# A change to a kernel

A Trainium2 kernel in Tile. Each change is traced through the code before it is run; then its result is given, and at the end why.

## The inputs

From the reference program:

~~~python
D_MODEL = 1024
BATCH = 1
SEQ = 2048
DEPTH = 1
DEC_BATCH = 8
DEC_SEQ = 1
PAST_LEN = 16384
PAGE_SIZE = 128
MIX_W = D_MODEL
GROUP_W = MIX_W // 2
RET_HEADS = 4
RET_DK = GROUP_W // RET_HEADS
RET_DV = GROUP_W // RET_HEADS
HG_HEADS = 4
HG_DK = GROUP_W // HG_HEADS
HG_DV = GROUP_W // HG_HEADS
N_IN_COLS = 8 * GROUP_W
CHUNK = 64
ROPE_BASE = 10000.0
NORM_EPS = 1e-6
kernel_name = "retention_hgrn2_parallel_heads_step"
_drawn_inputs = setup_inputs
def setup_inputs(seed: int = 0) -> dict:
    key = jax.random.key(seed)
    ks = jax.random.split(key, 12)
    f32 = jnp.float32
    return {
        "x_prompt": jax.random.normal(ks[0], (BATCH, SEQ, D_MODEL), f32),
        "x_sample": jax.random.normal(ks[1], (DEC_BATCH, DEC_SEQ, D_MODEL), f32),
        "state_ret": 0.3 * jax.random.normal(ks[2], (DEPTH, DEC_BATCH, RET_HEADS, RET_DK, RET_DV), f32),
        "state_hgrn": 0.3 * jax.random.normal(ks[3], (DEPTH, DEC_BATCH, HG_HEADS, HG_DK, HG_DV), f32),
        "norm_g": 1.0 + 0.01 * jax.random.normal(ks[4], (DEPTH, D_MODEL), f32),
        "w_in": jax.random.normal(ks[5], (DEPTH, D_MODEL, N_IN_COLS), f32) * D_MODEL ** -0.5,
        "ret_norm_g": 1.0 + 0.01 * jax.random.normal(ks[6], (DEPTH, GROUP_W), f32),
        "hg_norm_g": 1.0 + 0.01 * jax.random.normal(ks[7], (DEPTH, GROUP_W), f32),
        "hg_lb": 0.5 * jax.random.normal(ks[8], (DEPTH + 1, GROUP_W), f32),
        "w_out": jax.random.normal(ks[9], (DEPTH, 2 * GROUP_W, D_MODEL), f32) * (2 * GROUP_W) ** -0.5 * 0.5,
        "final_norm_g": 1.0 + 0.01 * jax.random.normal(ks[10], (D_MODEL,), f32),
    }
def setup_inputs(seed=0):
    import zlib
    import numpy as np
    out = dict(_drawn_inputs(seed))
    spreads = {}
    factors = {'norm_g': 11.37, 'ret_norm_g': 63.413, 'hg_norm_g': 62.221, 'final_norm_g': 33.311}
    for name, (base, spread) in spreads.items():
        noise = np.random.default_rng([zlib.crc32(name.encode()), seed]).standard_normal(out[name].shape)
        drawn = base * np.exp(spread * noise) if base else spread * noise
        out[name] = __import__('jax').numpy.asarray(drawn.astype(out[name].dtype))
    for name, factor in factors.items():
        out[name] = (out[name] * factor).astype(out[name].dtype)
    return out
~~~

## The kernel

This version passes the check below. Parts that the changes do not touch are left out, as marked.

~~~python
from contextlib import ExitStack
import numpy as np
import concourse.bass as bass
import concourse.tile as tile
from concourse import mybir
from concourse._compat import with_exitstack
from concourse.masks import make_identity
F32 = mybir.dt.float32
F32R = mybir.dt.float32r
U8 = mybir.dt.uint8
AF = mybir.ActivationFunctionType
ALU = mybir.AluOpType
PSUM = bass.MemoryType.PSUM
DRAM = bass.MemoryType.DRAM
P = 128
D = 1024
KT = D // P
T = 2048
HALF = T // 2
NB = 8
NH = 4
CH = HALF // P
GW = 512
EPS = 1e-6
KSCALE = P ** -0.5
GAMMA = [1.0 - 2.0 ** (-5 - h) for h in range(NH)]
LEVELS = [1, 2, 4, 8, 16, 32, 64]
SMALL = [1, 2, 4, 8, 16]
PACK = dict(gk=4, gkd=4, epsg=4, ng=8, hg_lb=8, id32=32, xs_t=64, lmask=16 * len(SMALL), causal=P)
PACK_AT = {n: sum(list(PACK.values())[:i]) for i, n in enumerate(PACK)}
PACK_W = sum(PACK.values())
# ... lines 32 to 34 left out
def step_kernel(ctx, tc, a, out):
# ... lines 36 to 38 left out
    sm = ctx.enter_context(tc.tile_pool(name="sm", bufs=2))
    xp = ctx.enter_context(tc.tile_pool(name="xp", bufs=1))
    wp = ctx.enter_context(tc.tile_pool(name="wp", bufs=3))
    rawp = ctx.enter_context(tc.tile_pool(name="rawp", bufs=6))
    edge = ctx.enter_context(tc.tile_pool(name="edge", bufs=1, side="right"))
    edge.tile([P, 120], F32, name="edge")
    ps_pj = ctx.enter_context(tc.tile_pool(name="ps_pj", bufs=2, space=PSUM))
# ... lines 46 to 52 left out
    vg_dram = [
        [[dr.tile([CH, P, GW], F32, tag=f"{x}{n}{ty}", name=f"{x}{n}{ty}") for ty in range(2)] for n in range(2)]
        for x in ("v_dram", "qg_dram", "kg_dram")
    ]
    qt_dram = dr.tile([2 * CH, P, GW], F32, tag="qt_dram", name="qt_dram")
# ... lines 58 to 60 left out
    w_sums_dram = [
        {op: dr.tile([P, 4, GW], F32, tag=f"ws{n}{op}", name=f"ws{n}{op}") for op in ("T1", "T2", "T3", "T4")}
# ... lines 63 to 92 left out
    const.tile([P, 104], F32, name="fill")
    dq, dk, df = (const.tile([P, 8, NB], F32, name=f"d{n}") for n in "qkf")
    def rsqrt_mean(dst, src, n, eps):
        pool.tensor_scalar(dst, src, 1.0 / n, eps, op0=ALU.mult, op1=ALU.add)
        pool.tensor_tensor(dst, dst, mhalf[: dst.shape[0], : dst.shape[1]], op=ALU.pow)
    def hi_lo(h, l, src):
        act.activation(h, src, AF.Copy)
        dve.tensor_tensor(l, src, h.bitcast(F32), op=ALU.subtract)
    def split(r, name):
        h = wp.tile([P, D], F32R, tag="wh", name=name + "h")
# ... lines 103 to 105 left out
    def behind(f):
        last = {}
        for i in reversed(nc.cur_bb.bb.instructions):
            if i.engine in (dve.engine, act.engine, sp.engine) and i.engine not in last:
                last[i.engine] = i
                if len(last) == 3:
                    break
        with ExitStack() as es:
            for i in last.values():
                es.enter_context(tc.issue_after(i))
            f()
    order = [(half, h) for half in range(2) for h in range(NH)]
    want = [g * NH + h for half, h in order for g in (HF, HQ)]
# ... lines 119 to 121 left out
    def w_load():
        if len(w_ready) < len(want):
            n, j = len(w_ready), want[len(w_ready)]
            if n >= 2 * NH:
                hl = tuple(wp.tile([P, D], F32R, tag="w" + t, name=f"w{n}_{t}") for t in "hl")
                for t, x in zip(hl, w_kept):
# ... lines 128 to 130 left out
            r = rawp.tile([P, D], F32, tag="raw", name=f"wr{n}")
            sp.dma_start(r, a["w_in"][j])
            w_ready.append(split(r, f"w{n}_"))
            for t, x in zip(w_ready[-1], w_kept):
                w_stores.append((x[n], t))
    def w_next(j):
        n = w_used[0]
        assert want[n] == j
        while len(w_ready) <= n:
            w_load()
        w_used[0] += 1
        while w_stores:
# ... lines 143 to 151 left out
        r = rawp.tile([P, 2, 512], F32, tag="raw", name=f"xr{blk}{kp}")
# ... lines 153 to 163 left out
    N_V = len(V_ORDER)
    vctx = ExitStack()
    vq = vctx.enter_context(tc.tile_pool(name="vq", bufs=1))
# ... lines 167 to 173 left out
    for n, op in enumerate(("B21", "B11")):
# ... lines 175 to 178 left out
    for op in ("T2", "T3", "T1", "B22", "T4"):
# ... lines 180 to 186 left out
    def bank(shape, name, at=None):
        if at is not None:
            return ((ps_pj, ps_lv)[at]).tile(shape, F32, tag=("pj", "lv")[at], name=name)
# ... lines 190 to 193 left out
    def tok_load(i):
        p = TOK[i]
        xr[i] = [rawp.tile([P, 4, 2 * P], F32, tag="raw", name=f"xr{i}{j}") for j in range(2)]
        for j, r in enumerate(xr[i]):
            src = a_dram[p] if spooled(i) else a["x_t"][p]
            sp.dma_start(r, src[:, 4 * j : 4 * j + 4])
        if spooled(i):
            sraw[i] = [rawp.tile([P, 2, 4, P], F32, tag="raw", name=f"S{n}_{i}") for n in range(2)]
            for n, r in enumerate(sraw[i]):
# ... lines 203 to 207 left out
    def slot(i):
        return (i - sum(same(n) for n in range(i + 1))) % 2
    def stats(i):
        p = V_ORDER[i]
        ms = sm.tile([P, 4], F32, tag="ms", name=f"ms{p}")
# ... lines 213 to 219 left out
        rsqrt_mean(rs_all[:, 2 * p : 2 * p + 2], ms[:, 0:2], D, EPS)
    spread_to = {}
    dgs = {}
    def spread_dg(i):
        t = vq.tile([P, GW], F32, tag="rk", name=f"dg{i}")
        dgs[i] = [t[:, :P], t[:, P : 2 * P]]
        for dg, c in zip(dgs[i], (2 * TOK[i], 2 * TOK[i] + 1)):
            dve.tensor_scalar(dg, ident, rs_all[:, c : c + 1], None, op0=ALU.mult)
    def spread(i):
        pt = ps_tr.tile([P, 2, P], F32, tag="tr", name=f"prs{i}")
        for j, dg in enumerate(dgs[i]):
# ... lines 231 to 235 left out
    def tok_ops(i):
        r0, r1 = xr[i]
        for j, r in enumerate((r0, r1)):
# ... lines 239 to 253 left out
        ta, tb = (rawp.tile([P, 2, 4, P], F32, tag="raw", name=f"S{n}_{i}") for n in range(2))
# ... lines 255 to 260 left out
        for n, t in enumerate(sraw[i]):
            sp.dma_start(s_dram[TOK[i]][n], t)
    sraw = {}
    def s_split(i, m):
        hl = split(sraw[i][m].rearrange("p s k t -> p (s k t)"), f"s{i}{m}")
        for n, op in enumerate((("S2", "S3"), ("S1", "S4"))[m]):
# ... lines 267 to 275 left out
    def v_out(n, c, ty, src):
        half, cc = divmod(c, CH)
        sp.dma_start(vg_dram[n][half][ty][cc], src)
    PRODUCTS = [("A11", "B11"), ("A12", "B21"), ("S2", "T2"), ("S3", "T3"), ("S1", "T1"), ("S4", "B22"), ("A22", "T4")]
    def three(ps, x, w, first, last, more=False):
        for n, (xx, ww) in enumerate(((x[0], w[0]), (x[0], w[1]), (x[1], w[0]))):
            pe.matmul(
                ps, xx, ww, start=(first and n == 0), stop=(last and n == 2), skip_group_check=more
            )
    CHAIN = [("A11", "B11", "a"), ("A12", "B21", "b"), ("S2", "T2", "a"), ("S1", "T1", "c"),
             ("S3", "T3", "a"), ("S4", "B22", "c"), ("A22", "T4", "a")]
    def turn(dst, src, cs, name):
        x = src.rearrange("p (h two d) -> p h two d", two=2, d=64)
        y = dst.rearrange("p (h two d) -> p h two d", two=2, d=64)
        t1, t2 = (vq.tile([P, GW], F32, tag="xn", name=f"t{n}{name}", bufs=2) for n in range(2))
# ... lines 291 to 296 left out
        dve.tensor_tensor(
            t1[:np_].rearrange("p (h d) -> p h d", d=64), src.rearrange("p (h d) -> p h d", d=64), c, op=ALU.mult
# ... lines 299 to 301 left out
        dve.tensor_tensor(dst, t1[:np_], t2[:np_], op=ALU.add)
# ... lines 303 to 306 left out
    def v_pair(i, after):
        n_set = i // N_V
        ca = 2 * TOK[i]
        box, banks = {}, {}
        def keep(tag, ps):
            box[tag] = vq.tile([P, GW], F32, tag="u2" if tag == "u2" else "s1", name=f"{tag}_{i}")
            act.activation(box[tag], ps, AF.Copy)
        def emit(c, ty, ps, plus):
            key = n_set == 2 and ty == 0
            if key:
# ... lines 317 to 321 left out
            src = o if plus else ps
            if plus == "p5":
                act.activation(o, ps, AF.Copy)
                dve.tensor_tensor(o, o, box[plus], op=ALU.add)
            elif plus:
                dve.tensor_tensor(o, ps, box[plus], op=ALU.add)
            elif not n_set:
                act.activation(o, ps, AF.Copy)
            if n_set and ty:
                sg = box[plus] if plus else o
                act.activation(sg, src, AF.Sigmoid)
                dve.tensor_tensor(o, src, sg, op=ALU.mult)
            elif n_set:
                turn(o, src, rot[i][:, c - ca], f"{i}{c}")
            if n_set == 1 and ty == 0:
                q_wait.append((c, o))
            elif not key:
                v_out(n_set, c, ty, o)
        for n, (x, w, b) in enumerate(CHAIN):
# ... lines 341 to 375 left out
    def tok_load0(i, k0):
        tag = {0: "s1", 4: "u2", 2: "rv", 6: "vo"}[k0]
        r = vq.tile([P, GW], F32, tag=tag, name=f"x0r{i}{k0}", bufs=3 if tag == "vo" else 1)
        x0r[i, k0] = r.rearrange("p (k t) -> p k t", k=2)
        sp.dma_start(x0r[i, k0], a["x_t"][V_ORDER[i], :, k0 : k0 + 2])
# ... lines 381 to 405 left out
    def w_sums(r0, r1):
# ... lines 407 to 410 left out
        return ("T2", r1[:, 1]), ("T3", r0[:, 1]), ("T1", r0[:, 0]), ("T4", r1[:, 0])
# ... lines 412 to 417 left out
            wr[kk] = rawp.tile([P, 2, GW], F32, tag="raw", name=f"wgr{n}{kk}")
# ... lines 419 to 428 left out
    def wg_decode_out(n):
        t, u = (vq.tile([NB, GW], F32, tag="vo", name=f"gd{n}{ty}", bufs=3) for ty in range(2))
        for ty, x in enumerate((t, u)):
# ... lines 432 to 437 left out
        hd = NH * (n - 1)
        sp.dma_start(dg_dram[hd : hd + NH].rearrange("u b d -> b u d"), u.rearrange("b (u d) -> b u d", d=P))
# ... lines 440 to 451 left out
    def wg_fetch(m, op):
        wg_raw[op] = []
        g_sums = w_sums_dram[m]
        if op not in g_sums:
            k0, c0 = 4 * (int(op[1]) - 1), GW * (int(op[2]) - 1)
        for n in range(2):
# ... lines 458 to 461 left out
            else:
                r = rawp.tile([P, 2, GW], F32, tag="raw", name=f"wg{m}{op}{n}")
                kk = slice(k0 + 2 * n, k0 + 2 * n + 2)
                sp.dma_start(r, a[f"w_{m}"][kk, :, c0 : c0 + GW].rearrange("k p n -> p k n"))
            wg_raw[op].append(r)
    def wg_split(op):
        h, l = Bop[op]
        for n, r in enumerate(wg_raw[op]):
            kk = slice(2 * n, 2 * n + 2)
            hi_lo(h[:, kk], l[:, kk], r)
    def decode_inputs():
        msd = sm.tile([NB, 2], F32, tag="msd", name="msd")
# ... lines 474 to 478 left out
        rsqrt_mean(rsd[:, 1:2], msd[:, 0:1], D, EPS)
        pool.tensor_scalar(rsd[:, 0:1], rsd[:, 1:2], KSCALE, None, op0=ALU.mult)
    def four(ps, x, w, first, last):
        for j in range(4):
            pe.matmul(ps[32 * j : 32 * j + x.shape[1]], x, w[:, j * 256 : j * 256 + 256], start=first, stop=last)
# ... lines 484 to 496 left out
    dgd = sm.tile([NB, NB], F32, tag="dgd", name="dgd", bufs=1)
    def decode_dg():
        dve.tensor_scalar(dgd, ident[:NB, :NB], rsd[:, 1:2], None, op0=ALU.mult)
    def decode_spread():
        pt = ps_tr.tile([P, NB], F32, tag="tr", name="prsd")
        pe.matmul(pt, ones[:NB, :], dgd, start=True, stop=True)
        rb = sm.tile([P, NB], F32, tag="rbd", name="rbd", bufs=1)
# ... lines 504 to 513 left out
    def plain_k(i, ps, c, ty, k, first, last):
        three(ps, av(i, f"A{c + 1}{k // 4 + 1}", k % 4), wv(f"B{k // 4 + 1}{ty + 1}", k % 4), first, last)
# ... lines 516 to 587 left out
    def r_begin():
        for x, tag in (("kT", "zl0"), ("rA", "zh1"), ("rS", "zl1")):
            zz[x] = abp.tile([P, GW], F32, tag=tag, name=x)
    heads = [slice(h * P, (h + 1) * P) for h in range(NH)]
    def r_load(c, x):
        rb_of[c, x] = vq.tile([P, GW], F32, tag="r" + x, name=f"r{x}{c}")
        src = qt_dram[c] if x == "q" else vg_dram["vg".index(x)][c // CH]["vg".index(x)][c % CH]
        sp.dma_start(rb_of[c, x], src)
    def r_flip(c):
        pt = ps_tr.tile([P, 4, P], F32, tag="tr", name=f"pkt{c}")
        for h, cc in enumerate(heads):
            pe.transpose(pt[:, h], rk[c][:, cc], ident)
        act.activation(zz["kT"], pt.rearrange("p a b -> p (a b)"), AF.Copy)
        for h, cc in enumerate(heads):
            act.activation(rk[c][:, cc], rk[c][:, cc], AF.Copy, scale=gkd[:, h : h + 1])
    def r_score(c):
        pa = ps_o.tile([P, 4, P], F32, tag="o", name=f"par{c}")
        for h, cc in enumerate(heads):
            pe.matmul(pa[:, h], zz["kT"][:, cc], rb_of[c, "q"][:, cc], start=True, stop=True)
        for h, cc in enumerate(heads):
            dve.scalar_tensor_tensor(zz["rA"][:, cc], pa[:, h], gk[:, h : h + 1], causal, op0=ALU.mult, op1=ALU.mult)
    def r_update(c):
        pu = ps_o.tile([P, 4, P], F32, tag="o", name=f"pur{c}")
        for h, cc in enumerate(heads):
            pe.matmul(pu[:, h], rk[c][:, cc], rb_of[c, "v"][:, cc], start=True, stop=True)
        rb_of[c, "u"] = pu
    def r_out(c):
        po = ps_o.tile([P, 4, P], F32, tag="o", name=f"por{c}")
        for h, cc in enumerate(heads):
# ... lines 617 to 620 left out
        for h, cc in enumerate(heads):
# ... lines 622 to 626 left out
        ms = sm.tile([P, 4], F32, tag="oms", name=f"omr{c}")
        for h, cc in enumerate(heads):
# ... lines 629 to 631 left out
        for h, cc in enumerate(heads):
# ... lines 633 to 636 left out
    def r_turn(c):
        o = rb_of[c, "o"]
        pt = ps_tr.tile([P, 4, P], F32, tag="tr", name=f"potr{c}")
        for h, cc in enumerate(heads):
            pe.transpose(pt[:, h], o[:, cc], ident)
        for h, cc in enumerate(heads):
# ... lines 643 to 646 left out
    def r_last():
        sf = vq.tile([P, GW], F32, tag="vo", name="sf", bufs=3)
        for h, cc in enumerate(heads):
# ... lines 650 to 653 left out
    def r_steps(p):
        ca, cb = 2 * p, 2 * p - 1
        cb = min(cb, 2 * N_V - 1)
        at = {}
        def put(n, *f):
            at.setdefault(n, []).extend(f)
# ... lines 660 to 673 left out
        return at
    n_tok = len(TOK)
    SPLIT_AT = 3
    for i in range(2, n_tok):
        after = {n: [] for n in range(7)}
# ... lines 679 to 702 left out
        if i + 2 < n_tok and not same(i + 2):
            at = 5 if i % N_V > 2 and i < 2 * N_V else 2
            if same(i + 1):
                at = 6
            after[at] += [lambda i=i: tok_load(i + 2)]
# ... lines 708 to 714 left out
        if m < 3:
# ... lines 716 to 718 left out
            if j == 7:
                after[0] += [lambda m=m: wg_decode_out(m)]
                for n, (_, op, _) in enumerate(CHAIN):
                    after[n] = [lambda m=m, op=op: wg_fetch(m, op)] + after[n]
        if i >= N_V - 1 and j in (7, 0) and i < n_tok - 1:
            for n, (_, op, _) in enumerate(CHAIN):
# ... lines 725 to 735 left out
    pools = {}
    def scan_pools():
        vctx.close()
        pools["ep"] = ectx.enter_context(tc.tile_pool(name="ep", bufs=1, side="right"))
        pools["vp"] = ctx.enter_context(tc.tile_pool(name="vp", bufs=12))
        pools["tp"] = ctx.enter_context(tc.tile_pool(name="tp", bufs=4))
        up = pools["up"] = rctx.enter_context(tc.tile_pool(name="up", bufs=1))
        pools["A"] = up.tile([P, CH, P], F32, tag="Ah", name="Ah")
        dve.memset(pools["A"], 0.0)
        pools["S"] = [up.tile([P, P], F32, tag=f"S{u}", name=f"S{u}") for u in range(NH)]
# ... lines 746 to 749 left out
    def seg_steps(w, half, seg, name, evac):
        t0, n, blk, b0 = seg
        box = {}
        def step(part):
            if part == 0:
                box["ps"] = ps_pj.tile([P, n], F32, tag="pj", name=f"pj{name}_{t0}")
# ... lines 756 to 758 left out
            ps = box["ps"]
            for k in range(part * 2, part * 2 + 2):
                kk = slice(k * P, (k + 1) * P)
                for i, (ww, x) in enumerate(((wh, xh), (wh, xl), (wl, xh))):
# ... lines 763 to 766 left out
        return [(n / 400, lambda p=p: step(p)) for p in range(4)] + [(0, lambda: evac(t0, n, box["ps"]))]
    def w_load_ahead():
        while len(w_ready) < min(w_used[0] + AHEAD, len(want)):
            w_load()
    def sub_steps(half, j, name, evac, seg_list=None):
        box = []
        def w():
            if not box:
                box.append(w_next(j))
            return box[0]
        return [seg_steps(w, half, seg, name, evac) for seg in SEGS[half]]
    def values(n, half, ty, h, g):
        v = pools["vp"].tile([P, 4, P], F32, tag="v", name=f"v{n}{half}{ty}{h}{g}")
        sp.dma_start(v, vg_dram[n][half][ty][4 * g : 4 * g + 4, :, h * P : (h + 1) * P].rearrange("c t d -> t c d"))
        return v
    def hgrn_proj(half, h):
        name = f"h{half}{h}"
        u = {}
        def alloc():
            if not u:
                for x, n, b in (("f", HALF + NB, 1), ("k", HALF + NB, 2), ("q", HALF + NB, 1), ("qt", HALF, 2)):
                    u[x] = pools["ep"].tile([P, n], F32, tag=f"u{x}", name=f"{x}{name}", bufs=b)
            return u
        def evac_f(t0, n, ps):
            f, k = alloc()["f"], u["k"]
            tt = slice(t0, t0 + n)
            xr = pools["tp"].tile([P, 512], F32, tag="tmp", name=f"fx{name}{t0}")
            sg = pools["tp"].tile([P, 512], F32, tag="tmp", name=f"fs{name}{t0}")
            act.activation(sg[:, :n], ps, AF.Sigmoid)
            act.activation(xr[:, :n], ps, AF.Sigmoid, scale=-1.0)
            act.activation(f[:, tt], sg[:, :n], AF.Identity, scale=lb1[:, h : h + 1], bias=lb[:, h : h + 1])
            act.activation(k[:, tt], xr[:, :n], AF.Copy, scale=lb1[:, h : h + 1])
        def evac_q(t0, n, ps):
            f, q, qt = (alloc()[x] for x in ("f", "q", "qt"))
            tt = slice(t0, t0 + n)
            sg = pools["tp"].tile([P, 512], F32, tag="tmp", name=f"qs{name}{t0}")
            act.activation(sg[:, :n], ps, AF.Sigmoid)
            dve.tensor_tensor(q[:, tt], ps, sg[:, :n], op=ALU.mult)
            m = min(t0 + n, HALF)
            dve.tensor_tensor(qt[:, t0:m], q[:, t0:m], f[:, t0:m], op=ALU.mult)
        steps = [
            sub_steps(half, HF * NH + h, "f" + name, evac_f),
# ... lines 809 to 817 stand in the diff
                c = 4 * g + j
                pe.transpose(pt[:, j], kT[:, c * P : (c + 1) * P], ident)
# ... lines 820 to 841 stand in the diff
            ms = sm.tile([P, 4], F32, tag="oms", name=f"oms{name}{g}")
            for j in range(4):
                jk = pools["tp"].tile([P, P], F32, tag="jk", name=f"jk{name}{g}{j}", bufs=1)
                act.activation(jk, po[:, j], AF.Square, accum_out=ms[:, j : j + 1])
            rs = sm.tile([P, 4], F32, tag="ors", name=f"ors{name}{g}")
            rsqrt_mean(rs, ms, P, eps)
            ob[g] = pools["tp"].tile([P, 4, P], F32, tag="ob", name=f"ob{name}{g}", bufs=2)
            for j in range(4):
                dve.scalar_tensor_tensor(
                    ob[g][:, j], po[:, j], rs[:, j : j + 1], gcol(4 * g + j), op0=ALU.mult, op1=ALU.mult
                )
        def tr(g):
            pt = ps_tr.tile([P, 4, P], F32, tag="tr", name=f"pot{name}{g}")
            for j in range(4):
                pe.transpose(pt[:, j], ob[g][:, j], ident)
            ot = pools["tp"].tile([P, 512], F32, tag="ot", name=f"ot{name}{g}", bufs=2)
            act.activation(ot, pt.rearrange("p a b -> p (a b)"), AF.Copy, scale=ng[:, hd : hd + 1])
            pool.dma_start(
                o_dram[hd, :, half * HALF + g * 512 : half * HALF + (g + 1) * 512], ot
            )
        return dict(k0=lambda: kt(0), k1=lambda: kt(1), u0=lambda: uu(0), u1=lambda: uu(1),
                    o0=lambda: oo(0), o1=lambda: oo(1), t0=lambda: tr(0), t1=lambda: tr(1))
# ... lines 864 to 868 left out
    def keep_state(half, hd, name):
        if half == 0:
            return None
        old = sm.tile([P, P], F32, tag="old", name=f"old{name}", bufs=1)
        dve.tensor_copy(old, pools["S"][hd - NH])
        return old
    def hgrn_rec(half, h, u):
        name = f"h{half}{h}"
        hd = NH + h
        f, k, q, qt = u["f"], u["k"], u["q"], u["qt"]
        A = pools["A"]
        box = {}
        vcol, gcol = (lambda c, n=n: box[n, c // 4][:, c % 4] for n in "vg")
        def load():
            for g in range(2):
                box["v", g], box["g", g] = values(0, half, 1, h, g), values(2, half, 1, h, g)
        def views(b):
            return (
                qt.rearrange("p (n two b) -> p n two b", two=2, b=b),
                k[:, :HALF].rearrange("p (n two b) -> p n two b", two=2, b=b),
            )
        def spans(li):
            if li == 0:
                return f[:, :HALF]
            at = HALF - (HALF >> (li - 1))
            return box["fp"][:, at : at + (HALF >> li)]
        def products():
            box["fp"] = pools["ep"].tile([P, HALF], F32, tag="fp", name=f"fp{name}")
# ... lines 897 to 902 stand in the diff
            nb = HALF // (2 * b)
            two = spans(li).rearrange("p (n two) -> p n two", two=2)
            dve.tensor_tensor(
                kv[:, :, 0, :], kv[:, :, 0, :], two[:, :, 1:2].to_broadcast([P, nb, b]), op=ALU.mult
            )
            dve.tensor_tensor(
                qv[:, :, 1, :], qv[:, :, 1, :], two[:, :, 0:1].to_broadcast([P, nb, b]), op=ALU.mult
            )
        def keep(li):
            b = LEVELS[li]
            ss = pools["ep"].tile([P, 3 * 512], F32, tag="kept", name=f"kept{name}{li}")
            act.activation(ss[:, 512:], k[:, :HALF], AF.Copy)
            act.activation(
                ss[:, :512].rearrange("p (n b) -> p n b", b=b), views(b)[0][:, :, 1, :], AF.Copy
            )
            box["kept"] = ss
            update(li)
        def small(dst, li, ss=None):
            b = LEVELS[li]
            m = 32 // (2 * b)
            for c in range(CH):
                for i in range(4):
                    at = c * P + 32 * i
                    if ss is None:
                        kk = k[:, at : at + 32]
                        n0 = (c * 4 + i) * m
                        qq = views(b)[0][:, n0 : n0 + m, 1, :]
                    else:
                        kk = ss[:, 512 + at : 512 + at + 32]
                        qq = ss[:, at // 2 : at // 2 + 16]
                    pe.matmul(dst[32 * i : 32 * i + 32, c], kk, qq, start=True, stop=True)
        def put(src, li):
            b = LEVELS[li]
            m = 32 // (2 * b)
            mk = lmask[:, li * 16 : (li + 1) * 16].rearrange("p (n b) -> p n b", b=b)
            dve.copy_predicated(
                box["Ab"].rearrange("p c (n two b) -> p c n two b", two=2, b=b)[:, :, :, 1, :],
                mk.unsqueeze(1).to_broadcast([P, CH, m, b]),
                src.rearrange("p c (n b) -> p c n b", b=b),
            )
        def scores0():
            box["Ab"] = pools["up"].tile([P, CH, 32], F32, tag="Ab", name=f"Ab{name}")
            pa = ps_lv.tile([P, 2, CH, 32], F32, tag="lv", name=f"pa{name}")
            pd, p0 = pa[:, 0], pa[:, 1, :, :16]
            for c in range(CH):
# ... lines 948 to 950 left out
            small(p0, 0)
            update(0)
            products()
            dve.tensor_tensor(
                box["Ab"], pd, id32.unsqueeze(1).to_broadcast([P, CH, 32]), op=ALU.mult
            )
            put(p0, 0)
            keep(1)
        def scores(li):
            pl = ps_lv.tile([P, 2, CH, 16], F32, tag="lv", name=f"pl{name}{li}")
            small(pl[:, 0], li, box["kept"])
            small(pl[:, 1], li + 1)
            update(li + 1)
            put(pl[:, 0], li)
            put(pl[:, 1], li + 1)
            keep(li + 2)
        def scores3():
            p5 = ps_lv.tile([P, CH, 32], F32, tag="lv", name=f"pl{name}5")
            p6 = ps_lv.tile([64, CH, 64], F32, tag="lv", name=f"pl{name}6")
            ss = box["kept"]
            for c in range(CH):
                for i in range(2):
                    at = c * P + 64 * i
                    pe.matmul(
                        p5[64 * i : 64 * i + 32, c], ss[:, 512 + at : 512 + at + 32],
                        ss[:, at // 2 : at // 2 + 32], start=True, stop=True,
                    )
            for c in range(CH):
                pe.matmul(
                    p6[:, c], k[:, c * P : c * P + 64], qt[:, c * P + 64 : (c + 1) * P],
                    start=True, stop=True,
                )
            update(6)
            for i in (0, 64):
                act.activation(A[i : i + 32, :, i + 32 : i + 64], p5[i : i + 32], AF.Copy)
            act.activation(A[0:64, :, 64:128], p6, AF.Copy)
# ... lines 987 to 1006 stand in the diff
    t_dram = {
        (x, n): dr.tile([P, 2, 4, GW], F32, tag=f"t{x}{n}", name=f"t_dram{x}{n}") for x in "hl" for n in range(2)
    }
    traw = {}
    def t_load_raw(k):
        traw[k] = [rawp.tile([P, 2, GW], F32, tag="raw", name=f"wot{k}{n}") for n in range(3)]
        for n in range(2):
            sp.dma_start(
                traw[k][n].rearrange("p a b -> p (a b)"), a["w_out"][(k + 4 * n) * P : (k + 4 * n + 1) * P, :]
            )
    def t_sum(k, n):
        ra, rb, t = traw[k]
# ... lines 1019 to 1026 left out
    def t_spool(k, n):
        ra, rb, t = traw[k]
        for x, y in zip("hl", split((t, ra)[n].rearrange("p a b -> p (a b)"), f"wos{k}{n}")):
            pool.dma_start(t_dram[x, n][:, :, k], y.bitcast(F32).rearrange("p (a b) -> p a b", a=2))
    dec = {}
    def d_load(hd):
        ty, h = divmod(hd, NH)
        S = rawp.tile([P, NB, P], F32, tag="raw", name=f"dS{hd}")
        vb = rawp.tile([P, NB, P], F32, tag="raw", name=f"dv{hd}")
        sp.dma_start(S, (a["state_ret"], a["state_hgrn"])[ty][0, :, h].rearrange("b d v -> d b v"))
        sp.dma_start(vb, vd_dram[ty, :, h * P : (h + 1) * P].partition_broadcast(P))
        dec["l", hd] = (S, vb)
    def d_mul(hd, n):
        ty, h = divmod(hd, NH)
        S, vb = dec["l", hd]
        if n == 0:
            kd = dk[:, hd].unsqueeze(2).to_broadcast([P, NB, P])
            dve.tensor_tensor(vb, vb, kd, op=ALU.mult)
        elif ty == 1:
            fd = df[:, hd].unsqueeze(2).to_broadcast([P, NB, P])
            dve.tensor_tensor(S, S, fd, op=ALU.mult)
    def d_add(hd):
        ty, h = divmod(hd, NH)
        S, vb = dec["l", hd]
# ... lines 1051 to 1053 left out
            dve.tensor_tensor(S, S, vb, op=ALU.add)
        if hd == 0:
            dec["q"] = pools["up"].tile([P, 8, 32], F32, tag="dqp", name="dqp")
            dve.tensor_copy(dec["q"][:, :, 8:32], zero.unsqueeze(1).to_broadcast([P, 8, 24]))
            dve.tensor_copy(dec["q"][:, :, 0:8], dq)
    def d_mm(hd):
        S, vb = dec["l", hd]
        ty, h = divmod(hd, NH)
        sp.dma_start(out[("new_ret_sample", "new_hgrn_sample")[ty]][0, :, h].rearrange("b d v -> d b v"), S)
        e = pools["tp"].tile([P, 512], F32, tag="tmp", name=f"de{hd}")
        pt = ps_o.tile([P, 256], F32, tag="o", name=f"pd{hd}")
        four(pt, dec["q"][:, hd], S.rearrange("p b d -> p (b d)"), True, True)
        act.activation(e[:, :256], pt, AF.Copy)
        for i in range(2):
            act.dma_start(d_dram[hd, i::2], e[i : i + 103 : 34, i * P : i * P + P])
    def d_norm():
        x = sm.tile([8 * NB, P], F32, tag="old", name="do", bufs=1)
        pool.dma_start(x, d_dram.rearrange("u b d -> (u b) d"))
        g = pools["tp"].tile([8 * NB, P], F32, tag="dgt", name="dgt", bufs=1)
        pool.dma_start(g, dg_dram.rearrange("u b d -> (u b) d"))
        dec["o"], dec["g"] = x, g
    def d_ms():
        x = dec["o"]
        ms = sm.tile([8 * NB, 1], F32, tag="dms", name="dms")
        jk = pools["tp"].tile([8 * NB, P], F32, tag="jk", name="dsq", bufs=1)
        act.activation(jk, x, AF.Square, accum_out=ms)
        rsqrt_mean(ms, ms, P, EPS)
        dec["ms"] = ms
    def d_rs():
        dve.scalar_tensor_tensor(dec["o"], dec["o"], dec["ms"], dec["g"], op0=ALU.mult, op1=ALU.mult)
    def d_tr():
        pt = ps_tr.tile([P, 8 * NB], F32, tag="tr", name="pdt")
        pe.transpose(pt, dec["o"], ident[: 8 * NB, : 8 * NB])
        dve.tensor_tensor(
            dq, pt.rearrange("p (u b) -> p u b", b=NB), ng.unsqueeze(2).to_broadcast([P, 8, NB]), op=ALU.mult
# ... lines 1089 to 1091 left out
        wd[k] = rawp.tile([P, D], F32, tag="raw", name=f"wd{k}")
        before = next(i for i in reversed(nc.cur_bb.bb.instructions) if i.engine == sp.engine)
# ... lines 1094 to 1099 left out
    def wd_out():
        y, ms = dec["y"], sm.tile([P, 2], F32, tag="yms", name="ymsd")[:NB]
        for i in range(2):
            cc = slice(i * GW, i * GW + GW)
            t = pools["tp"].tile([P, GW], F32, tag="tmp", name=f"yd{i}")[:NB]
# ... lines 1105 to 1110 left out
        rsqrt_mean(ms[:, 0:1], ms[:, 0:1], D, EPS)
# ... lines 1112 to 1114 left out
    for hd, at in enumerate((4.22, 5.01, 5.24, 6.01, 6.16, 6.31, 7.01, 7.22)):
        steps = [d_load, lambda hd: d_mul(hd, 0), lambda hd: d_mul(hd, 1), d_add, d_mm]
        for f, d in zip(steps, (0, 0.06, 0.085, 0.11, 0.25)):
            side_at.append((at + d, lambda f=f, hd=hd: f(hd)))
    for k, at in enumerate((0.5, 1.1, 2.1, 3.1)):
        steps = [t_load_raw] + [lambda k, n=n: t_sum(k, n) for n in range(4)]
        steps += [lambda k, n=n: t_spool(k, n) for n in range(2)]
        for f, d in zip(steps, (0, 0.1, 0.115, 0.13, 0.145, 0.17, 0.22)):
            side_at.append((at + d, lambda f=f, k=k: f(k)))
    side_at.sort(key=lambda t: t[0])
    def side_steps(i):
        return [(at - i, f) for at, f in side_at if i <= at < i + 1]
    def place(steps, extra):
        out_, extra = [], list(extra)
        for n, s in enumerate(steps):
            while extra and extra[0][0] <= n / len(steps):
# ... lines 1131 to 1142 stand in the diff
            at += w
        for _, s in rec[n:]:
            s()
    def weave(steps, extra, lo=0.0, hi=1.0):
        out_, n = [], 0
        for i, s in enumerate(steps):
            while n < len(extra) and lo + (hi - lo) * n / len(extra) <= i / len(steps):
                out_.append((0, extra[n]))
                n += 1
            out_.append(s)
        return out_ + [(0, e) for e in extra[n:]]
    def unit(i):
        half, h = order[i]
        u, subs = hgrn_proj(half, h)
        steps = []
        if i in SEG_MAJOR:
            for n in range(len(SEGS[half])):
# ... lines 1160 to 1164 left out
                steps += group
        else:
            for sub in subs:
                for g in sub:
                    steps += g
        return steps, u
    SEG_MAJOR = (0, 3, 4, 7)
    def x_steps(blk):
        if blk == 1:
            return [lambda kp=kp: x_split(1, kp, x_raw[1, kp]) for kp in range(4)] + [x_decode]
        raw = {}
        def load(kp):
            raw[kp] = x_load(blk, kp)
        def part(kp):
            behind(lambda: x_split(blk, kp, raw[kp]))
            if kp + 1 < 4:
                load(kp + 1)
        return [lambda: (x_alloc(blk), load(0))] + [lambda kp=kp: part(kp) for kp in range(4)]
# ... lines 1183 to 1187 left out
        def part(j):
            oh, ol = wo[i]
            k = 4 * i + j
            r = rawp.tile([P, D], F32, tag="raw", name=f"wor{k}")
            sp.dma_start(r, a["w_out"][k * P : (k + 1) * P, :])
            act.activation(oh[:, j], r, AF.Copy)
            dve.tensor_tensor(ol[:, j], r, oh[:, j].bitcast(F32), op=ALU.subtract)
        return [alloc] + [lambda j=j: part(j) for j in range(4)]
    x2 = x_steps(2)
    sides = {
        (0, 0): lambda: x_steps(1),
        (3, 1): lambda: x2[:3],
        (3, 2): lambda: x2[3:],
# ... lines 1201 to 1207 stand in the diff
        fill, u = unit(i)
        fill = place(fill, [(at, lambda f=f: behind(f)) for at, f in side_steps(i)])
        if i == 0:
            head = [n for n, (w, f) in enumerate(fill) if w][:8]
            early = [fill[n][1] for n in head]
            fill = [x for n, x in enumerate(fill) if n not in head]
            x_raw.update({(1, kp): x_load(1, kp) for kp in range(4)})
            for n, f in enumerate(early):
                f()
                if n in (0, 1, 2, 4, 6, 7):
                    tail_f.pop(0)()
            r_last()
            actx.close()
# ... lines 1221 to 1228 stand in the diff
    t1, t2 = [], []
    def topv(op, k):
        if op in ("T1", "T2"):
            return [t[k] for t in (t1 if op == "T1" else t2)]
        return [t[:, k] for t in Top[op]]
    def t_load(n, pair):
        for x, t in zip("hl", Top[n]):
            pool.dma_start(t, t_dram[x, pair[0]][:, pair[1]])
    def t2_load():
        for x in "hl":
            t2.append([pools["vp"].tile([P, GW], F32R, tag="v", name=f"oT2{x}{n}") for n in range(4)])
            for n in range(4):
                pool.dma_start(t2[-1][n], t_dram[x, 0][:, 0, n])
    def y_load(x_src, n, name):
        y = rawp.tile([P, D], F32, tag="raw", name=f"y{name}")
        sp.dma_start(y[:n], x_src)
        return y
    def finish_y(ps, y, dst, n, name, junk):
        ms = sm.tile([P, 2], F32, tag="yms", name=f"yms{name}")
# ... lines 1248 to 1252 left out
        rsqrt_mean(ms[:n, 0:1], ms[:n, 0:1], D, EPS)
# ... lines 1254 to 1256 left out
    def junk():
        junks[0] += 1
        return pools["tp"].tile([P, 512], F32, tag="tmp", name=f"yj{junks[0]}")
    oc = {}
    def o_load(c):
        r = rawp.tile([P, 8, P], F32, tag="raw", name=f"or{c}")
        sp.dma_start(r, o_dram[:, :, c * P : (c + 1) * P].rearrange("h p t -> p h t"))
        oc[c] = split(r.rearrange("p h t -> p (h t)"), f"oc{c}_")
    def out_steps(c):
        box = {}
        def part(kh, i, s):
            if (kh, i, s) == pairs[0] + (0,):
                if c not in oc:
                    o_load(c)
                if c + 2 < PLAIN:
                    o_load(c + 2)
                box["ps"] = [
# ... lines 1274 to 1276 left out
            ps = box["ps"][i]
            wh, wl = wo[kh]
            for k in range(4 * kh + 2 * s, 4 * kh + 2 * s + 2):
                kk = slice(k * P, (k + 1) * P)
                for n, (o, w) in enumerate(((oh, wh), (oh, wl), (ol, wh))):
                    pe.matmul(
                        ps, o[:, kk], w[:, k % 4, i * 512 : (i + 1) * 512],
                        start=(k == 0 and n == 0), stop=(k == KT - 1 and n == 2),
                    )
            if (kh, i, s) == pairs[1] + (0,):
                box["y"] = y_load(a["x_prompt"][0, c * P : (c + 1) * P, :], P, f"c{c}")
            if (kh, i, s) == pairs[-1] + (1,):
                rows = slice(c * P, (c + 1) * P)
                finish_y(box["ps"], box["y"], out["y_prompt"][0, rows, :], P, f"c{c}", junk)
        pairs = [(kh, i) for kh in range(2) for i in range(2)]
# ... lines 1292 to 1298 stand in the diff
        for c, r in zip((2 * i, 2 * i + 1), oraw[i]):
            sp.dma_start(r, o_dram[:, :, c * P : (c + 1) * P].rearrange("h p t -> p h t"))
    def op_views(i):
        ra, rb = oraw[i]
        return ra[:, 0:4], ra[:, 4:8], rb[:, 0:4], rb[:, 4:8]
    def queued(f, engines):
        with ExitStack() as es:
            for e in engines:
                before = next(i for i in reversed(nc.cur_bb.bb.instructions) if i.engine == e.engine)
                es.enter_context(tc.issue_after(before))
            f()
    def op_s12(i):
        a11, a12, a21, a22 = op_views(i)
        ta, tb = (rawp.tile([P, 2, 4, P], F32, tag="raw", name=f"oS{n}_{i}") for n in range(2))
        osum[i] = (ta, tb)
        dve.tensor_tensor(tb[:, 0], a21, a22, op=ALU.add)
        dve.tensor_tensor(ta[:, 0], tb[:, 0], a11, op=ALU.subtract)
    def op_s34(i):
        a11, a12, a21, a22 = op_views(i)
        ta, tb = osum[i]
        dve.tensor_tensor(ta[:, 1], a11, a21, op=ALU.subtract)
        dve.tensor_tensor(tb[:, 1], a12, ta[:, 0], op=ALU.subtract)
    def op_pair(i, src, n0, n1, pl=None):
        src = src.rearrange("p a b -> p (a b)") if len(src.shape) == 3 else src.rearrange("p s a b -> p (s a b)")
        if pl is None:
            h, l = split(src, f"op{i}{n0}")
        else:
            h, l = (pl.tile([P, D], F32R, tag="q" + t, name=f"op{i}{n0}{t}", bufs=2) for t in "hl")
            hi_lo(h, l, src)
        for n, o in enumerate((n0, n1)):
            oop[i, o] = [x[:, n * GW : (n + 1) * GW] for x in (h, l)]
    def op_a(i):
        op_pair(i, oraw[i][0], "A11", "A12")
    def op_s23(i):
        op_pair(i, osum[i][0], "S2", "S3")
    def op_s14(i):
        op_pair(i, osum[i][1], "S1", "S4", op)
    def op_a22(i):
        h, l = (pools["tp"].tile([P, GW], F32R, tag=t, name=f"op{i}A22{t}", bufs=2) for t in ("ks", "ob"))
        hi_lo(h, l, op_views(i)[3].rearrange("p a b -> p (a b)"))
        oop[i, "A22"] = (h, l)
    xro = {}
    def xr_load(i):
        for c in (2 * i, 2 * i + 1):
            xro[c] = op.tile([P, D], F32, tag="xro", name=f"xro{c}", bufs=3)
            sp.dma_start(xro[c], a["x_prompt"][0, c * P : (c + 1) * P, :])
    def y_sq(c, col, ms):
        jk = pools["tp"].tile([P, GW], F32, tag="tmp", name=f"yj{c}{col}")
        act.activation(jk, xro[c][:, col], AF.Square, accum_out=ms)
    def y_out(c, ms, last):
        rows = slice(c * P, (c + 1) * P)
        pool.tensor_tensor(ms[:, 0:1], ms[:, 0:1], ms[:, 1:2], op=ALU.add)
        rsqrt_mean(ms[:, 0:1], ms[:, 0:1], D, EPS)
        cols = [slice(0, 512), slice(512, D)] if last else [slice(0, D)]
        for n, cc in enumerate(cols):
# ... lines 1354 to 1356 left out
            ((sp, act)[n] if last else pool).dma_start(out["y_prompt"][0, rows, cc], xro[c][:, cc])
    def o_pair(i, after):
        ca, cb = 2 * i, 2 * i + 1
        last = cb == T // P - 1
        box = {}
        lo, hi = slice(0, GW), slice(GW, D)
        ms = {c: sm.tile([P, 2], F32, tag="yms", name=f"yms{c}") for c in (ca, cb)}
        def keep(key):
            box[key] = pools["tp"].tile([P, GW], F32, tag="tmp", name=f"o{key}_{i}")
            return box[key]
        for step, n in enumerate((0, 1, 2, 4, 5, 3, 6) if last else (0, 1, 2, 4, 5, 6, 3)):
# ... lines 1368 to 1373 left out
            if n == 0:
                act.activation(keep("s1"), ps, AF.Copy)
                dve.tensor_tensor(xa[:, lo], xa[:, lo], box["s1"], op=ALU.add)
# ... lines 1377 to 1379 left out
            elif n == 2:
                dve.tensor_tensor(keep("u2"), ps, box["s1"], op=ALU.add)
            elif n == 4:
                dve.tensor_tensor(keep("u4"), ps, box["u2"], op=ALU.add)
                dve.tensor_tensor(xa[:, hi], xa[:, hi], box["u4"], op=ALU.add)
                dve.tensor_tensor(xb[:, hi], xb[:, hi], box["u4"], op=ALU.add)
            elif n == 5:
# ... lines 1387 to 1389 left out
                dve.tensor_tensor(xb[:, lo], xb[:, lo], box["u2"], op=ALU.add)
            elif n == 3:
                dve.tensor_tensor(xb[:, hi], ps, xb[:, hi], op=ALU.add)
                dve.tensor_tensor(xb[:, lo], ps, xb[:, lo], op=ALU.add)
                y_sq(cb, hi, ms[cb][:, 0:1])
                if not last:
                    y_sq(cb, lo, ms[cb][:, 1:2])
                    y_out(cb, ms[cb], last)
            else:
                dve.tensor_tensor(xb[:, lo], xb[:, lo], ps, op=ALU.subtract)
                if last:
                    y_sq(cb, lo, ms[cb][:, 1:2])
                    y_out(cb, ms[cb], last)
            for f in after.get(step, ()):
                queued(f, (dve,) if i > p0 else (act,) if step == 6 else ())
    p0 = PLAIN // 2
    o_load(0)
# ... lines 1407 to 1427 stand in the diff
    for x in "hl":
        t1.append([
            pools["vp"].tile([P, GW], F32R, tag="v", name=f"oT1{x}{n}") if x == "h"
            else oe.tile([P, GW], F32R, tag=f"T1{x}{n}", name=f"oT1{x}{n}") for n in range(4)
        ])
        for n in range(4):
# ... lines 1434 to 1443 stand in the diff
        i, st_ = ((4, 0), (4, 4), (5, 1), (5, 4))[n]
        wd_at[i] += [(st_, lambda n=n: wd_load(2 * n)), (st_, lambda n=n: wd_load(2 * n + 1))]
        i, st_ = ((4, 3), (5, 0), (5, 4), (6, 1))[n]
        wd_at[i] += [(st_, lambda n=n: wd_mm(2 * n)), (st_, lambda n=n: wd_mm(2 * n + 1))]
    wd_at[2] += [(0, d_ms), (2, d_rs), (4, d_tr)]
    wd_at[5] += [(0, lambda: dec.update(y=y_load(a["x_sample"], NB, "d")))]
    wd_at[6] += [(2, wd_out)]
    for i in range(p0, n_pairs):
        after = {}
        if i + 1 < n_pairs:
            after = {
                0: [lambda i=i: op_load(i + 1)],
                1: [lambda i=i: op_a(i + 1)],
                2: [lambda i=i: op_s12(i + 1)],
                3: [lambda i=i: op_s34(i + 1)],
                4: [lambda i=i: op_s23(i + 1)],
                5: [lambda i=i: op_s14(i + 1), lambda i=i: xr_load(i + 1)],
                6: [lambda i=i: op_a22(i + 1)],
# ... lines 1462 to 1474 left out
def _layout(x_prompt, x_sample, state_ret, state_hgrn, norm_g, w_in, ret_norm_g, hg_norm_g,
# ... lines 1476 to 1499 left out
    half = P // 2
    expo = np.arange(half, dtype=f32) / f32(half)
# ... lines 1502 to 1512 left out
    arrays["epsg"] = (EPS * gam ** (-2 * s)).astype(f32)
# ... lines 1514 to 1542 left out
~~~

## The check

Each version is built for the chip and then run in the instruction-level simulator with its race detector on. The run must end, and the outputs must be finite and agree with the reference within bounds. A version can fail by a data race, a semaphore race, a deadlock, NaN or inf, wrong values, a read of memory that it has not written, or a refusal by the build. The simulator fills memory that was never written with NaN and refuses most reads of bytes that still belong to an earlier tile. Tile gives a tile its slot at its first write; tiles of one tag take their slots in the order in which the code first writes them, while other ready work may be reordered; a deadlock over slots is found when the kernel is built.

## Change 1, to the kernel above

~~~diff
--- before.py
+++ after.py
@@ -809,9 +809,12 @@
             sub_steps(half, HQ * NH + h, "q" + name, evac_q),
         ]
         return u, steps
-    def tail_steps(half, hd, acol, qcol, vcol, kT, decay, old, eps, gcol, name, ksb, ns):
-        st = pools["up"].tile([P, ns, P], F32, tag=f"st{ns}", name=f"st{name}")
+    def tail_steps(half, hd, acol, qcol, vcol, kT, decay, box, eps, gcol, name, ksb, ns):
         ob = {}
+        def st_tile():
+            if "st" not in box:
+                box["st"] = pools["up"].tile([P, ns, P], F32, tag=f"st{ns}", name=f"st{name}")
+            return box["st"]
         def kt(g):
             pt = ps_tr.tile([P, 4, P], F32, tag="tr", name=f"pk{name}{g}")
             for j in range(4):
@@ -820,22 +823,24 @@
             ksb[g] = pools["tp"].tile([P, 4, P], F32, tag="ks", name=f"ks{name}{g}", bufs=2)
             act.activation(ksb[g], pt, AF.Copy)
         def uu(g):
+            st = st_tile()
             pu = ps_lv.tile([P, 4, P], F32, tag="lv", name=f"pu{name}{g}")
             for j in range(4):
                 pe.matmul(pu[:, j], ksb[g][:, j], vcol(4 * g + j), start=True, stop=True)
             for j in range(4):
                 c = 4 * g + j
                 dst = st[:, c % ns] if c < CH - 1 else pools["S"][hd - NH]
-                src = old if c == 0 else st[:, (c - 1) % ns]
+                src = box["old"] if c == 0 else st[:, (c - 1) % ns]
                 if src is None:
                     dve.tensor_copy(dst, pu[:, j])
                 else:
                     dve.scalar_tensor_tensor(dst, src, decay(c), pu[:, j], op0=ALU.mult, op1=ALU.add)
         def oo(g):
+            st = st_tile()
             po = ps_o.tile([P, 4, P], F32, tag="o", name=f"po{name}{g}")
             for j in range(4):
                 c = 4 * g + j
-                src = old if c == 0 else st[:, (c - 1) % ns]
+                src = box["old"] if c == 0 else st[:, (c - 1) % ns]
                 pe.matmul(po[:, j], acol(c), vcol(c), start=True, stop=src is None)
                 if src is not None:
                     pe.matmul(po[:, j], qcol(c), src, start=False, stop=True)
@@ -897,6 +902,8 @@
             for li in range(len(LEVELS)):
                 two = spans(li).rearrange("p (n two) -> p n two", two=2)
                 dve.tensor_tensor(spans(li + 1), two[:, :, 0], two[:, :, 1], op=ALU.mult)
+            box["dec"] = sm.tile([P, CH], F32, tag="dec", name=f"dec{name}")
+            dve.tensor_copy(box["dec"], spans(len(LEVELS)))
         def update(li):
             b = LEVELS[li]
             qv, kv = views(b)
@@ -987,20 +994,22 @@
             for i in range(4):
                 pp = slice(32 * i, 32 * i + 32)
                 act.activation(A[pp, :, pp], box["Ab"][pp], AF.Copy)
-        old = keep_state(half, hd, name)
         t = tail_steps(
             half, hd, lambda c: A[:, c], lambda c: qt[:, c * P : (c + 1) * P], vcol, k,
-            lambda c: spans(7)[:, c : c + 1], old, EPS, gcol, name, {}, CH,
+            lambda c: box["dec"][:, c : c + 1], box, EPS, gcol, name, {}, CH,
         )
+        def begin():
+            box["old"] = keep_state(half, hd, name)
         def last():
             if half == 1:
                 pool.dma_start(out["new_hgrn_prompt"][0, 0, h], pools["S"][hd - NH])
-        steps = [(1.0, scores0), (2.3, lambda: scores(1)), (0, load), (2.3, lambda: scores(3)), (2.3, scores3)]
-        steps += [(1.9, t["k0"]), (0.3, t["k1"]), (0.9, t["u0"]), (0.8, t["u1"]),
-                  (1.2, t["o0"]), (0.6, t["o1"]), (1.4, t["t0"]), (0.6, t["t1"]), (0, last)]
+        levels = [(0.08, scores0), (0.3, lambda: scores(1)), (0.4, load), (0.52, lambda: scores(3)),
+                  (0.74, scores3), (0.93, t["k0"]), (0.96, t["k1"])]
+        rest = [(0.02, begin), (0.12, t["u0"]), (0.24, t["u1"]), (0.36, t["o0"]), (0.44, t["o1"]),
+                (0.6, t["t0"]), (0.7, t["t1"]), (0.7, last)]
         if half == 0:
-            steps.insert(0, (0, lambda: collect(h, u)))
-        return steps
+            levels.insert(0, (0.0, lambda: collect(h, u)))
+        return levels, rest
     def collect(h, u):
         for dst, key in ((dq, "q"), (dk, "k"), (df, "f")):
             dve.tensor_copy(dst[:, NH + h], u[key][:, HALF:])
@@ -1131,12 +1140,12 @@
                 out_.append((0, extra.pop(0)[1]))
             out_.append(s)
         return out_ + [(0, s) for _, s in extra]
-    def merge(fill, rec, span=0.98):
-        total, due = sum(w for w, _ in fill), sum(w for w, _ in rec)
-        at, n, need = 0.0, 0, 0.0
+    def merge(fill, *recs):
+        rec = sorted((t for r in recs for t in r), key=lambda t: t[0])
+        total = sum(w for w, _ in fill)
+        at, n = 0.0, 0
         for w, s in fill:
-            while n < len(rec) and (need + rec[n][0]) * span * total <= at * due:
-                need += rec[n][0]
+            while n < len(rec) and rec[n][0] * total <= at:
                 rec[n][1]()
                 n += 1
             s()
@@ -1201,7 +1210,7 @@
         (4, 0): lambda: x_steps(3),
         (7, 1): lambda: wo_steps(0),
     }
-    rec = []
+    levels, rest, late = [], [], []
     tail = r_steps(N_V)
     tail_f = [lambda n=n: [f() for f in tail[n]] for n in sorted(tail)]
     for i in range(len(order)):
@@ -1221,8 +1230,9 @@
             x0p.append(ctx.enter_context(tc.tile_pool(name="x0p", bufs=1, side="right")))
             x_alloc(1)
             scan_pools()
-        merge(fill, rec)
-        rec = hgrn_rec(*order[i], u)
+        merge(fill, levels, late)
+        late = rest
+        levels, rest = hgrn_rec(*order[i], u)
     fg = pools["tp"].tile([P, D], F32, tag="fg", name="fg", bufs=1)
     sp.dma_start(fg, a["final_norm_g"].partition_broadcast(P))
     Top = {}
@@ -1292,7 +1302,7 @@
         if c == PLAIN - 1:
             pairs = [(kh, i) for i in (1, 0) for kh in range(2)]
         return [(1.3, lambda kh=kh, i=i, s=s: part(kh, i, s)) for kh, i in pairs for s in range(2)]
-    PLAIN = 2
+    PLAIN = 4
     oraw, osum, oop = {}, {}, {}
     def op_load(i):
         oraw[i] = [rawp.tile([P, 8, P], F32, tag="raw", name=f"or{c}") for c in (2 * i, 2 * i + 1)]
@@ -1407,21 +1417,20 @@
     o_load(1)
     wo1 = wo_steps(1)
     wo1[0]()
-    for n, s in zip((0, 2, 4, 5), wo1[1:]):
-        rec.insert(n, (0, s))
     Top["T4"] = [w[:, :, GW:] for w in wo[0]]
     Top["B11"] = [w[:, :, :GW] for w in wo[0]]
     Top["B21"] = [w[:, :, :GW] for w in wo[1]]
     Top["B22"] = [w[:, :, GW:] for w in wo[1]]
     fill = []
-    for c in range(2):
+    for c in range(PLAIN):
         fill += out_steps(c)
     fill = place(fill, sorted([
-        (0.05, d_norm), (0.3, t2_load), (0.35, lambda: op_load(1)), (0.55, lambda: op_s12(1)),
-        (0.65, lambda: op_s34(1)), (0.75, lambda: op_a(1)), (0.85, lambda: op_s23(1)),
-        (0.9, lambda: t_load("T4", (1, 0))),
+        *((0.02 + 0.04 * n, s) for n, s in enumerate(wo1[1:])),
+        (0.2, d_norm), (0.6, t2_load), (0.65, lambda: op_load(p0)), (0.75, lambda: op_s12(p0)),
+        (0.8, lambda: op_s34(p0)), (0.85, lambda: op_a(p0)), (0.9, lambda: op_s23(p0)),
+        (0.95, lambda: t_load("T4", (1, 0))),
     ], key=lambda t: t[0]))
-    merge(fill, rec, 0.95)
+    merge(fill, [(0.6 * at, f) for at, f in levels], [(0.6 * at, f) for at, f in late], [(0.58 + 0.5 * at, f) for at, f in rest])
     rctx.close()
     ectx.close()
     oe = ctx.enter_context(tc.tile_pool(name="oe", bufs=1, side="right"))
@@ -1434,10 +1443,10 @@
             pool.dma_start(t1[-1][n], t_dram[x, 1][:, 1, n])
     op = ctx.enter_context(tc.tile_pool(name="op", bufs=1))
     Top["T3"] = [op.tile([P, 4, GW], F32R, tag="T3" + t, name="oT3" + t) for t in "hl"]
-    xr_load(1)
-    op_s14(1)
+    xr_load(p0)
+    op_s14(p0)
     t_load("T3", (0, 1))
-    op_a22(1)
+    op_a22(p0)
     n_pairs = T // P // 2
     wd_at = {i: [] for i in range(p0, n_pairs)}
     for n in range(4):
~~~

### Trace

1. The hunks in order.
 - `tail_steps` takes `box` in place of `old`, makes `st` (pool `up`, tag `st8`) at first use, and reads `box["old"]`.
 - `products` copies `spans(7)` into a new `sm` tile, tag `dec`, `[P, 8]`.
 - `hgrn_rec` moves `keep_state` into `begin` and returns two lists, `levels` (scores, load, k0, k1) and `rest` (begin, u, o, t, last).
 - `merge` takes several lists with absolute positions.
 - The unit loop runs `levels` of unit i-1 and `rest` of unit i-2 inside fill i.
 - `PLAIN` goes 2 to 4. The final fill has 32 steps, new side positions (`d_norm` at 0.2, `t2_load` at 0.6), and three lists scaled by 0.6, 0.6 and 0.58 + 0.5·at.
 - The tail uses `p0` where it had 1.

2. Does `dec` hold the right bytes? `at = 1024 - (1024 >> 6)` is 1008, and `HALF >> 7` is 8, so the source is `fp[:, 1008:1016]`, eight columns into `[P, 8]`. VectorE reads and writes SBUF, which is legal. The copy sits after the last product in the loop. `sm` has 2 buffers: in fill i, dec(i-1) is written at 0.08, while dec(i-2) is read at 0.12 and 0.24. dec(i) comes one fill later. That closes with two live tiles.

3. `fp`, `kept`, `Ab`: each has one buffer, and after the copy only `levels` touches them. `levels` lists never overlap each other, and the rest reads `box["dec"]`. Nothing is held over.

4. Is `A` overwritten too early? `oo` of unit i-2 reads it at 0.36 and 0.44; `scores3` of unit i-1 writes it at 0.74. The code order has reads first, so the tracked write-after-read edge orders them. `ks` has two buffers, written at 0.93 and 0.96, and read at 0.12 and 0.24 of the next fill. That closes too.

5. Are three `uqt` tiles live with `bufs=2`? In fill i, qt(i-1) serves the levels and qt(i-2) serves `oo` until 0.44. qt(i) is first written by `evac_q`. For units with `SEG_MAJOR`, a first segment of 512 gives weight 1.28 for f and 1.28 for q out of about 5.16, so the q evacuation comes at about 0.496. `merge` checks before every step, the zero-weight evacuation included, so o1 (0.44) is issued first. Other units run all of f first, so q comes after 0.5. `SEGS` and the group lines are left out, so the margin rests on a first segment of 512; on that reading the slot is freed by earlier code. `uk` is last read by k1 in the previous fill.

6. `vp` tag `v`, 12 buffers: load of i-1 at 0.4 adds 4 to the 4 of i-2, so 8. In the final merge, unit 7 loads at 0.24 and unit 6 ends its reads at 0.264. `t2_load` near 0.6 takes 8 beside unit 7's 4, exactly 12. The T1 tiles come after the merge, when unit 7's values have all been read. No shortage.

7. State `S`: unit h writes `S[h]` in fill h+2, and unit 4+h copies it in fill h+6 or in the final merge. The state exists before `begin` reads it. `src is None` is still evaluated with `box["old"]` set, since begin at 0.02 precedes u0 at 0.12 in its list.

8. The `old` slot itself. `keep_state` makes `sm.tile([P, P], F32, tag="old", ..., bufs=1)`. A second user is in `d_norm`: `x = sm.tile([8 * NB, P], F32, tag="old", name="do", bufs=1)`, filled by `pool.dma_start(x, d_dram...)`. Before the change, unit 7's copy was issued while `hgrn_rec` was being called, ahead of `d_norm`. In what order are they first written now?
 - Unit 6's `begin`: 0.6·0.02 = 0.012 of the final fill.
 - `d_norm`: position 0.2 in `place`; 32 steps, so before step 7 (7/32 = 0.219).
 - Unit 7's `begin`: 0.58 + 0.5·0.02 = 0.59, about step 19.
 The order on the single slot is therefore old(6), `do`, old(7).

9. old(6) is last read by `oo(0)` at 0.6·0.36 = 0.216, so the `do` load may wait for a matmul that depends on no `do` byte. That step can resolve by itself.

10. When is `do` released? Its accessors are `d_ms`, `d_rs` (`dve.scalar_tensor_tensor(dec["o"], ...)`) and `d_tr` (`pe.transpose(pt, dec["o"], ...)`). They are placed by `wd_at[2] += [(0, d_ms), (2, d_rs), (4, d_tr)]`, and run in `o_pair(2, ...)`, well after the merge. `begin` of unit 7 (half 1, so it does not return None) performs `dve.tensor_copy(old, ...)`, a first write to the slot, and cannot get it until all three finish.

11. Could the scheduler pull those three ahead of old(7)? Other ready work may be reordered, so this must be tested against their own slots.
 - `d_ms` writes `jk` in `tp`, tag `jk`, `bufs=1`. `oo` of unit 7 writes `jk` tiles of the same tag earlier in the code. Tiles of a tag are first written in code order, so `dsq` comes after unit 7's `jk` writes.
 - Those are `act.activation(jk, po[:, j], AF.Square, ...)`. For c = 0, `po` needs `pe.matmul(po[:, j], qcol(c), src, ...)` with `src = box["old"]`, which is old(7).
 - `d_tr` separately writes tag `tr` of `ps_tr`, after unit 7's `pot` tiles, which need `ob`, which needs the same `po`.
 The chain closes: old(7) waits for `do` to be released; `do` waits for `d_ms` and `d_tr`; these wait for unit 7's `jk` and `tr` tiles; those wait for old(7). No left-out line can remove a printed accessor of `do`.

12. Remaining places. `wd_at` now starts at key 2, and `wd_at[2]` exists. `o_load(c + 2)` is bounded by `PLAIN`. Chunks 0 to 3 and pair 2 lie in tokens below 1024, and their hgrn heads are written by half 0 units whose rests ended before the final fill. The new `wo1` positions 0.02 to 0.14 precede the second half of chunk 0's weights by code order or by the tracked dependencies only if part 0 falls before its reader: kh = 1 starts at step 4 (0.125), while the last part is placed at 0.14, before step 5. Chunk 0's step 4 reads k = 4 and 5, parts 0 and 1; step 5 reads k = 6 and 7, with part 3 issued just before it. That holds.

13. Weighing: the data moves to `dec`, `A`, `ks` and `v` all close. The forecast rests on the one-buffer tag `old`, where `d_norm` has slipped between unit 6's and unit 7's saved states. The cycle holds on every schedule, because two independent same-tag orders close it, and it should be reported when slots are allotted at build time.

Verdict before the run: it deadlocks (chance of passing: 4 in 100).

### Result

The version deadlocked.

~~~text
DeadlockException: Deadlock detected!
Tile oldh13_10246 (needed by I-10247, InstTensorCopy from kernel.py::878) is waiting for a slot of tag 'old' of pool 'sm' (bufs=1); all of that tag's slots are held by do_9958.
Tile oT1h0_10483 (needed by I-10487, InstDMACopy from kernel.py::1443) is waiting for a slot of tag 'v' of pool 'vp' (bufs=12); all of that tag's slots are held by oT2h0_10254, oT2h1_10255, oT2h2_10256, oT2h3_10257, oT2l0_10262, oT2l1_10263, oT2l2_10264, oT2l3_10265, v01130_9980, v01131_9984, v21130_9982, v21131_9986.
Tile op3A11h_10561 (needed by I-10563, InstActivation from kernel.py::99) is waiting for a slot of tag 'wh' of pool 'wp' (bufs=3); all of that tag's slots are held by oc3_h_9990, op2A11h_10415, op2S2h_10433.
Tile oS0_3_10580 (needed by I-10602, InstTensorTensor from kernel.py::1329) is waiting for a slot of tag 'raw' of pool 'rawp' (bufs=6); all of that tag's slots are held by oS1_2_10330, oS1_3_10581, or5_10287, or6_10536, or7_10537, yc3_10407.
If the tiles on a line above must be live at the same time, raise bufs= for their tag or give some of them another tag.
  line 1547, in kernel: with tile.TileContext(nc) as tc, tc.manual_schedule(engines={mybir.EngineType.PE}):
~~~

## Trying a fix

Steps 8 to 11 found it: `oldh13` needs the one slot of tag `old` in pool `sm`, held by `do`. The `oT1h0` line follows, since `v01130` to `v21131` are unit 7's values. A repair must place `d_norm` behind unit 7's `begin` at 0.59; a separate tag would cost SBUF.

~~~diff
--- before.py
+++ after.py
@@ -1427,5 +1427,5 @@
     fill = place(fill, sorted([
         *((0.02 + 0.04 * n, s) for n, s in enumerate(wo1[1:])),
-        (0.2, d_norm), (0.6, t2_load), (0.65, lambda: op_load(p0)), (0.75, lambda: op_s12(p0)),
+        (0.62, d_norm), (0.6, t2_load), (0.65, lambda: op_load(p0)), (0.75, lambda: op_s12(p0)),
         (0.8, lambda: op_s34(p0)), (0.85, lambda: op_a(p0)), (0.9, lambda: op_s23(p0)),
         (0.95, lambda: t_load("T4", (1, 0))),
~~~

Unit 7's `begin` comes before step 19 of 32 and `d_norm` before step 20, so the slot order is old(6), old(7), `do`. The last reader of old(7), `oo(0)` at 0.76, needs nothing of `do`, and `d_ms` still follows in pair 2. No space is added. The waits on `v`, `wh` and `raw` look like consequences, because their holders end with unit 7 and chunk 3; a race or slot cycle hidden in left-out lines remains the risk. Chance of passing: 77 in 100.

The patched version passed the check.

The code gives the order old(6), old(7), `do`, and the run shows that no slot cycle is left; the patched version was not run on a chip. The patch cures the fault and gives up `d_norm`'s early start under chunks 0 to 2. "A repair must place" is too strong: an own tag for `do` also breaks the circle. "because their holders end with unit 7 and chunk 3" is false: `op2A11h`, `or5` and the `oT2` tiles serve later pairs.

## Why change 1 failed

The rule is that a slot goes at first write, in code order within a tag (stated with the check). Before the change, `old = keep_state(half, hd, name)` ran while `hgrn_rec` built unit 7's list, ahead of the final fill. So unit 7's copy preceded `d_norm`, wherever `d_norm` stood in that fill.

On a chip. The build stops while the instructions are being ordered, so no program exists and nothing reaches a chip.

The trace in hindsight. The forecast was right. Step 8 decided it with the order old(6), `do`, old(7); steps 10 and 11 closed the circle through `jk` and `tr`.

Step 5 is false in its weights: "weight 1.28 for f and 1.28 for q out of about 5.16". `n / 400` is charged on each of four parts, so a 512-column segment weighs 5.12, and two passes over 1032 columns weigh 20.64. The ratio 0.496 survives. That step also rested on the left-out `SEGS`.

Step 6's "No shortage" stands despite the `v` line, since unit 7's values stay unread only through the cycle. The patched version, differing only in the position of `d_norm`, settles that doubt and those of steps 2 to 5 and 12 for the simulator.

To carry over. When a change defers the first write of a tile, list every other user of its tag and compare first-write positions. Then check whether the tiles now ahead can fill all of the tag's slots, and whether the release of each needs any access that must wait for the deferred tile.
